# A change to a kernel

A Trainium2 kernel in Tile. Each change is traced through the code before it is run; then its result is given, and at the end why.

## The inputs

From the reference program:

~~~python
D_MODEL = 1024
BATCH = 1
SEQ = 128
DEPTH = 2
DEC_BATCH = 1
DEC_SEQ = 512
PAST_LEN = 128
GRID_W = 64
EPS = 1e-6
CHUNK = 64
SHORT_CONV = 3
N_EVEN = (DEPTH + 1) // 2
N_ODD = DEPTH // 2
HY_W = D_MODEL // 2
HY_ORDER = 2
HY_EMB = 33
HY_BANDS = (HY_EMB - 1) // 2
HY_FILTER_HIDDEN = 64
HY_TARGET = 1e-2
HY_FAST = 0.3
HY_SLOW = 1.5
M_HEADS = 4
M_DH = (D_MODEL // 2) // M_HEADS
M_W = M_HEADS * M_DH
EV_CONV = 3 * HY_W + 2 * M_W
EV_PROJ = EV_CONV + 2 * M_W + 4 * M_HEADS
EV_OUT_IN = HY_W + M_W
SSD_INNER = 2 * D_MODEL
SSD_HEADDIM = 64
SSD_HEADS = SSD_INNER // SSD_HEADDIM
SSD_GROUPS = 8
SSD_HPG = SSD_HEADS // SSD_GROUPS
SSD_STATE = 128
SSD_CONV_DIM = SSD_INNER + 2 * SSD_GROUPS * SSD_STATE
OD_PROJ = SSD_INNER + SSD_CONV_DIM + 2 * SSD_HEADS
FFN_HIDDEN = -(-8 * D_MODEL // (3 * 256)) * 256
kernel_name = "hybrid_hyena_mlstm_ssd_prefix_diffusion_step"
~~~

The reference program's inputs, by name, type and shape:

~~~text
x_prompt: float32 [1, 128, 1024]
x_sample: float32 [1, 512, 1024]
state_mlstm_C: float32 [1, 1, 2, 4, 128, 128]
state_mlstm_n: float32 [1, 1, 2, 4, 128]
state_mlstm_m: float32 [1, 1, 2, 4]
state_ssd: float32 [1, 1, 2, 32, 64, 128]
c: float32 [1, 1024]
c_ctx: float32 [1024]
mod_w: float32 [2, 1024, 6144]
mod_b: float32 [2, 6144]
norm1_g: float32 [2, 1024]
norm2_g: float32 [2, 1024]
ffn_w1: float32 [2, 1024, 2816]
ffn_w3: float32 [2, 1024, 2816]
ffn_w2: float32 [2, 2816, 1024]
final_g: float32 [1024]
ev_in_w: float32 [1, 1024, 3600]
ev_conv_w: float32 [1, 3, 2560]
ev_conv_b: float32 [1, 2560]
hy_w1: float32 [1, 33, 64]
hy_b1: float32 [1, 64]
hy_w2: float32 [1, 64, 64]
hy_b2: float32 [1, 64]
hy_w3: float32 [1, 64, 2048]
hy_freq: float32 [1, 64]
hy_bias: float32 [1, 2, 512]
m_gate_b: float32 [1, 16]
m_norm_g: float32 [1, 512]
ev_out_w: float32 [1, 1024, 1024]
od_in_w: float32 [1, 1024, 6208]
od_conv_w: float32 [1, 3, 4096]
od_conv_b: float32 [1, 4096]
ssd_dt_bias: float32 [1, 2, 32]
ssd_A_log: float32 [1, 2, 32]
ssd_D: float32 [1, 32]
ssd_norm_g: float32 [1, 2048]
od_out_w: float32 [1, 2048, 1024]
~~~

## The kernel

This version passes the check below. Parts that the changes do not touch are left out, as marked.

~~~python
import numpy as np
import concourse.bass as bass
import concourse.tile as tile
from concourse import mybir
F32 = mybir.dt.float32
F32R = mybir.dt.float32r
BF16 = mybir.dt.bfloat16
AF = mybir.ActivationFunctionType
ALU = mybir.AluOpType
T = 640
NC = 128
TA = 384
# ... lines 13 to 19 left out
WT = ("wraw", "whi", "wlo", "wraw", "whi", "wlo", "wraw")
# ... lines 21 to 31 left out
NPL = 12
# ... lines 33 to 35 left out
NR = 8
# ... lines 37 to 51 left out
WG = 4
PAIRS = (0, 4, 1, 5, 2, 6, 3, 7)
CHUNKS = ((0, 6), (6, 12), (12, 18), (18, 22))
# ... lines 55 to 57 left out
def units(tiles):
# ... lines 59 to 68 left out
def layout(P):
    P = {k: np.asarray(v) for k, v in P.items()}
    A = {}
# ... lines 72 to 84 left out
    w13, w2, w2q = [], [], []
# ... lines 86 to 96 left out
def parts(x64):
# ... lines 98 to 100 left out
    hi = b.astype(np.uint32).view(np.float32).reshape(x.shape)
# ... lines 102 to 131 left out
def even_layout(P, A, ng, modb):
# ... lines 133 to 135 left out
    wg = np.zeros((1024, 128), np.float32)
# ... lines 137 to 155 left out
    fl = [hy_feats(512, i) for i in lat]
# ... lines 157 to 195 left out
def odd_layout(P, A):
    w = P["od_in_w"][0]
    z, xs, B, C = (weight_tiles(w[:, a:b]) for a, b in ((0, 2048), (2048, 4096), (4096, 5120), (5120, 6144)))
# ... lines 199 to 236 left out
    A.update(selq=selq, selv=selv, onq=onq, onv=onv, dmask=dm, ind=ind, gm=gm)
class Kern:
    def __init__(self, tc, I, O):
        self.tc, self.nc, self.I, self.O = tc, tc.nc, I, O
    def build(self):
        tc = self.tc
        with tc.tile_pool(name="const", bufs=1) as cp, \
             tc.tile_pool(name="w", bufs=1) as wp, \
             tc.tile_pool(name="hbuf", bufs=1) as hp, \
             tc.tile_pool(name="tmp", bufs=1) as tp, \
             tc.tile_pool(name="dram", bufs=1, space=bass.MemoryType.DRAM) as dp:
# ... lines 248 to 250 left out
            rp = tc.tile_pool(name="root", bufs=1, side="right", reuse_waits="tile")
# ... lines 252 to 254 left out
            with self.psum("o", mm=3, aux=3, md=2):
                last = self.odd()
            with self.psum("g", mm=3, aux=3, md=0):
                self.ffn(1, last)
                rp.__exit__(None, None, None)
                self.xp.__exit__(None, None, None)
    def psum(self, name, **bufs):
        self.psb = bufs
        return self.PsumPhase(self, name)
    class PsumPhase:
        def __init__(self, k, name):
            self.k, self.pool = k, k.tc.tile_pool(name="ps" + name, bufs=1, space=bass.MemoryType.PSUM,
                                                  reuse_waits="tile")
        def __enter__(self):
            self.k.pp = self.pool.__enter__()
        def __exit__(self, *a):
            return self.pool.__exit__(*a)
    def tick(self, n=1):
        for _ in range(n):
            while self.bg:
                try:
                    next(self.bg[0])
                    break
                except StopIteration:
                    self.bg.pop(0)
    def settle(self):
        while self.bg and self.open:
            self.tick()
    def even(self):
        nc, tc, I = self.nc, self.tc, self.I
        right = dict(bufs=1, side="right", reuse_waits="tile")
        cvp = tc.tile_pool(name="cv", bufs=1, reuse_waits="tile")
        self.cv = cvp.__enter__()
        with tc.tile_pool(name="mat", **right) as matp:
            with tc.tile_pool(name="qkv", **right) as vp:
# ... lines 290 to 296 stand in the diff
                    get = self.stream(I["evw"])
                    with tc.manual_schedule(engines={mybir.EngineType.PE}):
                        for c in START:
                            if c == "g":
                                get(0), get(8)
                            else:
                                next(gens[c])
                    h2 = self.h2
                    self.filter_loads(fp, self.mu[:, 0:1])
                    self.load_mats(matp, self.hL[LM].bitcast(F32)[:, 0:1])
                    f = self.filter(fp, h2)
                    for _ in f:
                        pass
                    self.bg.append(self.mod(0, (2, 3, 4, 5), fp, self.mu[:, 0:1]))
                    self.conv_pads(self.cv, 1)
                    self.mid = True
                    self.mlstm_in(vp, get)
                    self.mid = False
                    self.tick(99)
                    self.settle()
                with self.psum("m", **PM), tc.tile_pool(name="ml", **right) as mp:
                    self.mlstm(mp)
                    self.z = [None] * 4
                    self.hyena_in(get, range(HB), "mm")
                    self.tick(99)
            with self.psum("h", fw=4, iv=3, md=1), tc.tile_pool(name="hy", **right) as yp:
# ... lines 323 to 328 left out
                self.get = self.stream(I["evow"], NE)
# ... lines 330 to 380 left out
        self.U, self.nconv = [], 0
# ... lines 382 to 386 left out
    def load_mats(self, p, after=None):
        nc, I = self.nc, self.I
# ... lines 389 to 397 left out
    def load_inv(self, p, m, after=None):
        nc, I = self.nc, self.I
# ... lines 400 to 409 left out
    def split(self, src, h, lo, eng=None):
        self.nc.scalar.activation(h, src, AF.Copy)
        (eng or self.nc.vector).tensor_tensor(lo, src, h.bitcast(F32), op=ALU.subtract)
# ... lines 413 to 415 left out
        nc.scalar.activation(a, ps, AF.Identity, scale=fr, bias=fb)
# ... lines 417 to 429 left out
        self.fl = dict(delta=c[:, 0:512], negt=c[:, 512:524], sgn=c[:, 524:525])
# ... lines 431 to 465 left out
    def filter(self, p, h2):
# ... lines 467 to 470 left out
        tt, pool, add, sub = nc.vector.tensor_tensor, nc.gpsimd.tensor_tensor, ALU.add, ALU.subtract
        fl = lambda v: v.rearrange("p a b -> p (a b)")
        for o, half in [(o, h) for o in range(2) for h in range(2)]:
            acc = self.t(p, (128, 2, 256), "kacc", 1)
            parts_ = []
            for ut in range(2):
# ... lines 477 to 483 left out
                H = self.t(p, (128, 4, 256), "kb", 6, F32R)
                L = self.t(p, (128, 4, 256), "kb", 6, F32R)
# ... lines 486 to 488 left out
            for q in range(4):
                ps = self.ps("aux")
                for f in range(2):
                    for ut in range(2):
                        H, L = parts_[ut]
# ... lines 494 to 508 left out
            H = self.t(p, (128, 2, 256), "kb", 6, F32R)
            L = self.t(p, (128, 2, 256), "kb", 6, F32R)
# ... lines 511 to 522 left out
    def windowed(self, p, h2, o, half, c0, tcol, acc, first):
        nc, f_ = self.nc, self.fl
        fl = lambda v: v.rearrange("p a b -> p (a b)")
        kw = []
        for j in range(2):
            win = self.t(p, (128, 2, 256), "win", 1)
            ps = self.ps("aux")
            for i in range(2):
                F = 2 * j + i
# ... lines 532 to 546 left out
        nc.vector.tensor_tensor(fl(s), fl(kw[0]), fl(kw[1]), op=ALU.add)
        nc.vector.tensor_tensor(fl(kw[1]), fl(kw[0]), fl(kw[1]), op=ALU.subtract)
# ... lines 549 to 551 left out
        ps = self.ps("aux")
# ... lines 553 to 558 left out
    def shifts(self, pool, p, scale=1.0, bias=0.0):
# ... lines 560 to 564 left out
        U = self.U[self.nconv % len(self.U)]
        self.nconv += 1
        src = ((1, 0, p[0][:, 0:128]), (130, 128, p[0][:, 128:384]), (386, 384, p[1][:, 0:256]))
# ... lines 568 to 580 left out
    def hy_forward(self, p, half, o):
        nc = self.nc
        fl = lambda v: v.rearrange("p a b -> p (a b)")
# ... lines 584 to 602 left out
        src = {"a": (aH, aL), "d": (dH, dL)}
        Y = {}
        for par in range(2):
            C, S = self.ps("fw"), self.ps("fw")
# ... lines 607 to 624 left out
        C = self.ps("fw")
# ... lines 626 to 633 left out
        slots = [self.t(p, (128, 256), f"Yc{i}", 2, F32R) for i in range(4)]
# ... lines 635 to 637 left out
    def hy_inverse(self, p, half, o, Y):
        nc = self.nc
        for ci in range(2):
# ... lines 641 to 645 left out
            U, V = self.ps("iv"), self.ps("iv")
# ... lines 647 to 679 left out
        t1, t2, t3, t4 = (v[:, 0:n] for v in tmp)
        nc.vector.tensor_tensor(t1, C, kC, op=ALU.mult)
        nc.vector.tensor_tensor(t2, S, kS, op=ALU.mult)
        nc.vector.tensor_tensor(t3, C, kS, op=ALU.mult)
        nc.vector.tensor_tensor(t4, S, kC, op=ALU.mult)
        nc.gpsimd.tensor_tensor(t3, t3, t4, op=ALU.add)
        if fix:
            nc.vector.tensor_tensor(t3[0:1, 0:fix], t1[0:1, 0:fix], t2[0:1, 0:fix], op=ALU.add)
        nc.gpsimd.tensor_tensor(t1, t1, t2, op=ALU.subtract)
# ... lines 689 to 691 left out
        nc, I = self.nc, self.I
# ... lines 693 to 719 left out
        nc, I = self.nc, self.I
# ... lines 721 to 750 left out
        nc, I = self.nc, self.I
        stt = nc.vector.scalar_tensor_tensor
# ... lines 753 to 760 left out
        nc.scalar.activation(e, e, AF.Exp, scale=-1.0)
# ... lines 762 to 804 left out
        nc, I = self.nc, self.I
# ... lines 806 to 825 left out
    def mlstm(self, p):
        nc, I = self.nc, self.I
        stt = nc.vector.scalar_tensor_tensor
# ... lines 829 to 844 left out
        C = {}
# ... lines 846 to 885 left out
        for c in range(5):
# ... lines 887 to 894 left out
            S = self.ps("aux")
# ... lines 896 to 944 left out
    def odd(self):
        nc, tc, I = self.nc, self.tc, self.I
        right = dict(bufs=1, side="right", reuse_waits="tile")
# ... lines 948 to 951 left out
        with tc.tile_pool(name="yz", **right) as zp:
# ... lines 953 to 956 left out
            with tc.tile_pool(name="gate", **right) as self.gp:
                with tc.tile_pool(name="ssd", **right) as sp:
# ... lines 959 to 965 left out
    def od_out(self, acc, ng, gates):
        nc, tc, I = self.nc, self.tc, self.I
        right = dict(bufs=1, side="right", reuse_waits="tile")
        g1 = self.modA[1, 2]
        with tc.tile_pool(name="yk", **right) as kp, tc.tile_pool(name="nrmo", **right) as self.nq:
# ... lines 971 to 1004 left out
    def open_x(self, src):
        self.xp = self.tc.tile_pool(name="xres", bufs=1, reuse_waits="tile")
# ... lines 1007 to 1010 left out
    def load_x(self, src, after=None):
# ... lines 1012 to 1015 left out
    def ssd(self, p, acc):
        nc, I = self.nc, self.I
        stt = nc.vector.scalar_tensor_tensor
        get = self.stream(I["odw"], NPL)
        fl = lambda v: v.rearrange("p a b -> p (a b)")
# ... lines 1021 to 1036 left out
        QT, VT = self.ssd_dt(p, k, pd)
        i0 = 8
        for g in range(8):
            if g % 4 == 0:
                LT, RV, R = self.ssd_rows(p, k, QT, VT, g // 4)
# ... lines 1042 to 1060 left out
    def ssd_gate(self, get, i0, g, acc):
        nc, p = self.nc, self.gp
        for b in range(2):
# ... lines 1064 to 1068 left out
            hb = self.shifts(p, pr, 0.5)
# ... lines 1070 to 1080 left out
    def ssd_dt(self, p, k, pr):
        nc = self.nc
        q = [t[:, j] for t in [self.t(self.zp, (128, 2, T), f"yz{3 + i}") for i in range(4)] for j in range(2)]
        v, ab, e, rst = q[0:4]
# ... lines 1085 to 1091 left out
        nc.scalar.activation(e, ab, AF.Exp, scale=-1.0)
# ... lines 1093 to 1099 left out
        V = e
# ... lines 1101 to 1116 left out
        ps = self.ps("aux")
# ... lines 1118 to 1125 left out
        ps = self.ps("aux")
# ... lines 1127 to 1137 left out
    def ssd_rows(self, p, k, QT, VT, s):
        nc = self.nc
        LT = []
        RV = self.t(p, (128, T), "RV", 1, F32R)
        selq = self.t(p, (128, 2, 2, 128), "S0", 1, F32R)
        nc.gpsimd.dma_start(selq, self.I["selq"])
        for d in range(3):
            src, sel, on, out = (VT, k["selv"][:, s], k["onv"], RV)
            if d < 2:
                out = self.t(p, (128, T), f"LT{d}", 1, F32R)
                src, sel, on = QT, selq[:, s, d], k["onq"][:, d:d + 1]
# ... lines 1149 to 1153 left out
        R = []
# ... lines 1155 to 1162 left out
    def ssd_group(self, p, k, g, cv, LT, RV, R, idb, mkb):
        nc, I = self.nc, self.I
        stt = nc.vector.scalar_tensor_tensor
        fl = lambda v: v.rearrange("p a b -> p (a b)")
# ... lines 1167 to 1179 left out
        S = {}
        s0 = self.t(p, (128, 2, 256), "S0", 1)
# ... lines 1182 to 1197 left out
        E, W, EA = {}, {}, {}
# ... lines 1199 to 1269 left out
    def ps(self, tag="mm"):
        if tag == "ab":
            self.flip = not self.flip
            tag = ("mm", "aux")[self.flip]
        return self.pp.tile([128, 512], F32, name=tag, tag=tag, bufs=self.psb[tag])
    def hb(self, x, k, n=T):
        return self.t(self.hp, (128, 644), f"h{x}{k}", 1, F32R)[:, 0:n]
    def t(self, pool, shape, tag, bufs=1, dt=F32):
        return pool.tile(list(shape), dt, name=tag, tag=tag, bufs=bufs)
    def consts(self, p):
        nc, cp, I = self.nc, self.cp, self.I
# ... lines 1281 to 1292 left out
        cst = cp.tile([128, 493], F32, name="cst")
        nc.sync.dma_start(cst, I["cst"])
        self.ident = cst[:, 0:128]
        self.ng, self.modb, self.gateb, self.mng, self.evcw, self.hyb = (
            cst[:, 128:208].rearrange("p (a k c) -> p a k c", a=5, c=2),
            cst[:, 208:400].rearrange("p (l v k c) -> p l v k c", l=2, v=6, c=2),
            cst[:, 400:401], cst[:, 401:405], cst[:, 405:485].rearrange("p (b c) -> p b c", c=4),
            cst[:, 485:493].rearrange("p (o c) -> p o c", c=4))
        self.scond = self.t(self.tp, (128, 256), "scond")
# ... lines 1302 to 1308 stand in the diff
        nc = self.nc
        ms = {v: self.cp.tile([128, 8, 2], F32, name=f"mod0_{v}") for v in (0, 1)}
        self.modA[0, 0], self.modA[0, 1] = ms[0], ms[1]
        rs = []
        def load(n, gate=None):
            for _ in range(n):
                i = len(rs)
                p, tag, bufs = slots[i]
                r = self.t(p, (128, 1024), tag, bufs)
                if gate is not None and i < 15:
                    nc.gpsimd.tensor_copy(r[:, 0:1], gate)
                nc.sync.dma_start(r, self.I["mod0"][i // 8, 1 - i // 4 % 2, i % 4])
                rs.append(r)
        load(8)
        def turn(half, v, ps, ev):
            hs = slice(4 * half, 4 * half + 4)
# ... lines 1325 to 1332 left out
        for half in range(2):
            if half:
                load(8, rs[G0][:, 0:1])
            last = None
            for v in (1, 0):
# ... lines 1338 to 1351 left out
                last = v, ps, ev
# ... lines 1353 to 1355 left out
    def mod(self, l, which, pool, after=None):
        nc = self.nc
        def load(i):
            src = self.I["modw"][6 * l + which[i // 8] - 2, i % 8]
            if pool is self.wp:
                return self.raw_unit(src)
            r = self.t(pool, (128, 1024), "modr", MB)
            if after is not None and i < 2:
                nc.gpsimd.tensor_copy(r[:, 0:1], after)
            nc.sync.dma_start(r, src)
            return r
        n = 8 * len(which)
        rs = [load(i) for i in range(1 if pool is self.wp else MB)]
        for i, v in enumerate(which):
# ... lines 1370 to 1386 left out
            src = pt[:, 0:256].rearrange("p (h j c) -> p j h c", h=2, j=4)
# ... lines 1388 to 1406 left out
        self.rb = self.rstd_from(accs, 1.0 / 1024, bits, wide)
        yield
    def rstd_from(self, accs, scale, bits=False, wide=False):
        *_, rb = self.rstd_steps(accs, scale, bits, wide)
        return rb
    def rstd_steps(self, accs, scale, bits, wide=False):
# ... lines 1413 to 1428 left out
        rb = self.t(self.rp or self.nq, (128, T + 4 * wide), "rb", 1)
# ... lines 1430 to 1462 left out
        for _ in range(3):
# ... lines 1464 to 1466 left out
    def norm_0(self, more):
# ... lines 1468 to 1475 left out
        rb = self.rstd_steps(sq[:1], 1.0 / 1024, True)
        next(rb)
        yield
        rb = next(rb)
# ... lines 1480 to 1482 left out
        A, sh = self.modA[0, 1], self.modA[0, 0]
# ... lines 1484 to 1499 left out
    def unit_split(self, src, eng=None):
        r = self.raw_unit(src.rearrange("p k c -> p (k c)"))
        h, lo = [self.t(self.wp, (128, 1024), f"w{x}", 2, F32R) for x in ("hi", "lo")]
        self.split(r, h, lo, eng)
        return h, lo
    def stream(self, src, pool=0):
        nc = self.nc
        have = {}
        def get(i):
            u = i // 8
            if u not in have:
                if len(have) > 1:
                    del have[min(have)]
                have[u] = self.unit_split(src[u], nc.gpsimd if u < pool else None)
            h, lo = have[u]
            j = (i % 8) * 128
            return h[:, j:j + 128], lo[:, j:j + 128]
        return get
    def block(self, get, i0, rh, rl, tag="mm"):
        return self.blocks(get, [(i0, tag)], rh, rl)[0]
    def blocks(self, get, which, rh, rl, ks=None):
        nc = self.nc
        n, T_ = len(rh), rh[0].shape[-1]
        P = [(self.ps(tag)[:, 0:384], self.ps(tag)[:, 0:T_ - 384]) for _, tag in which]
        for k0, k1 in ks or ((0, n),):
            for (i0, _), (pA, pB) in zip(which, P):
                for k in range(k0, k1):
                    h, lo = get(i0 + k)
                    f, l = k == 0, k == n - 1
                    if k == 4 and self.mid:
                        self.tick()
# ... lines 1531 to 1534 left out
                    nc.tensor.matmul(pA, lo, rh[k][:, 0:384], start=False, stop=l)
                    nc.tensor.matmul(pB, lo, rh[k][:, 384:T_], start=False, stop=l)
        self.tick()
        return P
    def ffn(self, l, last):
        nc = self.nc
        g2 = self.modA[l, 5]
        right = dict(bufs=1, side="right", reuse_waits="tile")
        with self.tc.tile_pool(name=f"hT{l}", **right) as hq, self.tc.tile_pool(name=f"fw{l}", **right) as wq:
# ... lines 1544 to 1564 stand in the diff
                        self.residual(d, self.block(get2, 4 * d, uH, uL, "ab"), g2)
                        next(raw)
                    next(raw)
                else:
                    self.nq = fp
                    self.finish(hq, wq, uH, uL, g2)
    def raw_h(self, p, A, sh):
        nc = self.nc
        self.nq = p
        rstd = self.rstd_bc(add=nc.gpsimd.tensor_tensor, sq=(None, ("u", 4)))
        self.hH, self.hL = [], []
        for d in range(8):
            H, L = [self.hb(x, (d + 4) % 8, 642) for x in "HL"]
            nc.scalar.activation(H[:, 640:642], sh[:, d], AF.Copy)
            nc.gpsimd.tensor_tensor(L[:, 640:642], sh[:, d], H[:, 640:642].bitcast(F32), op=ALU.subtract)
            for s, e, c in CLS:
                nc.scalar.activation(H[:, s:e], self.x[d][:, s:e], AF.Copy, scale=A[:, d, c:c + 1])
                nc.vector.scalar_tensor_tensor(L[:, s:e], self.x[d][:, s:e], A[:, d, c:c + 1],
                                               H.bitcast(F32)[:, s:e], op0=ALU.mult, op1=ALU.subtract)
            self.hH.append(H)
            self.hL.append(L)
# ... lines 1586 to 1589 left out
    def norm_quads(self, hq, fp, A, sh, last):
        nc = self.nc
        X = {}
        N = 322
        vec, sub = nc.vector.tensor_tensor, ALU.subtract
        def parts_of(n, p, nms, tag):
            H, L = (self.t(p, (128, n), f"h{x}{tag}", 1, F32R) for x in "HL")
            for i, nm in enumerate(nms):
                X[nm] = tuple(v[:, N * i:N * i + N] for v in (H, L))
# ... lines 1599 to 1602 left out
        def sums(k, b1, b2, P1):
            P3 = parts_of(3 * N, hq, (("T2", k), ("T3", k), ("T4", k)), f"T{k}")
            pool = (vec, nc.gpsimd.tensor_tensor)[k in TQ]
            t = self.t(fp, (128, 1024), "wg", WG)
            pool(t[:, z], b2[:, z], b1[:, z], op=ALU.add)
            vec(b1[:, z], b1[:, z], b1[:, a], op=sub)
            vec(t[:, a], b2[:, z], b1[:, z], op=ALU.add)
            vec(t[:, 2 * N:3 * N], b2[:, a], t[:, a], op=sub)
            self.split(t[:, a], P3[0][:, a], P3[1][:, a])
            self.split(b1[:, z], P1[0][:, z], P1[1][:, z])
            self.split(t[:, z2], P3[0][:, z2], P3[1][:, z2], nc.gpsimd if k in TS else None)
        for k in range(4):
            b = []
            for d in (k, k + 4):
                tt = self.t(fp, (128, 2 * N), f"nt{k % 2}", 2)
                nc.gpsimd.tensor_copy(tt.rearrange("p (h n) -> p h n", n=N)[:, :, 0:2],
                                      sh[:, d].unsqueeze(1).to_broadcast([128, 2, 2]))
                last(d)
                for s, e, o, c in ((0, 128, 2, 0), (128, 320, 2, 1), (320, 640, 4, 1)):
                    if SC(d, s):
                        nc.scalar.activation(tt[:, s + o:e + o], self.x[d][:, s:e], AF.Copy, scale=A[:, d, c:c + 1])
# ... lines 1624 to 1627 left out
                b.append(tt)
            b1, b2 = b
            P1 = parts_of(2 * N, hq, (("B11", k), ("T1", k)), f"B{k}")
            P2 = parts_of(2 * N, self.hp, (("B21", k), ("B22", k)), f"{k + 4}")
            self.split(b1[:, a], P1[0][:, a], P1[1][:, a])
            self.split(b2, *P2, nc.gpsimd if k in TB else None)
            if k >= DQ:
                sums(*late)
            late = k, b1, b2, P1
            if not DQ:
                sums(*late)
        if DQ:
# ... lines 1640 to 1805 stand in the diff
    def finish(self, p, wq, uH, uL, g2):
        nc = self.nc
        g = self.ng[:, 4, :, 0:1]
        n = len(uH)
        W = []
        for i in range(4):
            r = self.raw_unit(self.I["w2"][1, i])
            W.append([self.t(*((wq, (128, 1024), f"w{x}f{1 - i}", 1) if i < 2 else (self.wp, (128, 1024), "w" + x, 2)),
                             F32R) for x in ("hi", "lo")])
            self.split(r, *W[i])
        for gi, (s, e) in enumerate(GRP):
            accs = []
            o2 = [self.t(p, (128, 2, e - s), f"h{'HL'[gi]}T{i}") for i in range(4)]
            out = lambda d: o2[d // 2][:, d % 2]
            for d in range(8):
                q = self.ps("ab")[:, 0:e - s]
                for k in range(n):
                    c = 128 * (d % 2 * n + k)
                    h, lo = (v[:, c:c + 128] for v in W[d // 2])
                    nc.tensor.matmul(q, h, uH[k][:, s:e], start=k == 0, stop=False)
                    nc.tensor.matmul(q, h, uL[k][:, s:e], start=False, stop=False)
                    nc.tensor.matmul(q, lo, uH[k][:, s:e], start=False, stop=k == n - 1)
                x = self.x[d][:, s:e]
                for a, b in SEGS:
                    if s <= a < e:
                        self.residual_part(d, q, s, a, b, g2)
                t = self.t(p, (128, 644), f"h{'HL'[d % 2]}B{d // 2}")[:, s:e]
# ... lines 1833 to 1835 left out
                else:
                    accs.append(t)
                if d in XG[gi]:
                    nc.scalar.activation(out(d), x, AF.Copy, scale=g[:, d])
            rb = self.rstd_grp(p, accs, s, e)
            for d in range(8):
                if d in XG[gi]:
                    nc.gpsimd.tensor_tensor(out(d), out(d), rb[1], op=ALU.mult)
                else:
                    nc.vector.scalar_tensor_tensor(out(d), self.x[d][:, s:e], g[:, d], rb[0], op0=ALU.mult,
# ... lines 1846 to 1848 left out
                elif d % 2:
                    nc.sync.dma_start(self.O["y"][:, d - 1:d + 1, s:e], o2[d // 2])
    def rstd_grp(self, p, accs, s, e):
        nc = self.nc
        n = (e - s) // 128
        pc = self.ps("ab")
        for b in range(n):
            for i, a in enumerate(accs):
# ... lines 1857 to 1864 left out
                                ri.unsqueeze(2).to_broadcast([128, n, 128]), op=ALU.mult)
        q = self.ps("ab")
        for b in range(n):
            nc.tensor.matmul(q[:, 128 * b:128 * b + 128], self.ones, dg[:, 128 * b:128 * b + 128],
                             start=True, stop=True)
        rb = self.t(self.nq, (128, 644), "nt0", 2)[:, 0:e - s]
        nc.scalar.activation(rb, q[:, 0:e - s], AF.Copy)
        return q[:, 0:e - s], rb
    def residual_part(self, d, q, o, s, e, g):
# ... lines 1874 to 1886 stand in the diff
    with tile.TileContext(nc, schedule_with_timeline_sim=True) as tc:
        Kern(tc, I, O).build()
    r = run_bass_kernel_spmd(nc, [{"in_" + k: v for k, v in A.items()}], core_ids=[0])
    return unpack({k: r.results[0]["out_" + k] for k in OUTS})
def unpack(R):
    y = R["y"].transpose(1, 0, 2).reshape(1024, T).T
    C = R["mC"].transpose(0, 2, 1, 3)[None, None]
    f = np.ascontiguousarray
    return (f(y[None, :128]), f(y[None, 128:]), f(C[..., :128]), f(C[..., 128]), R["m"].reshape(1, 1, 2, 4),
            f(R["sS"].reshape(8, 2, 128, 4, 64).transpose(1, 0, 3, 4, 2).reshape(1, 1, 2, 32, 64, 128)))
~~~

## The check

Each version is built for the chip and then run in the instruction-level simulator with its race detector on. The run must end, and the outputs must be finite and agree with the reference within bounds. A version can fail by a data race, a semaphore race, a deadlock, NaN or inf, wrong values, a read of memory that it has not written, or a refusal by the build. The simulator fills memory that was never written with NaN and refuses most reads of bytes that still belong to an earlier tile. Tile gives a tile its slot at its first write; tiles of one tag take their slots in the order in which the code first writes them, while other ready work may be reordered; a deadlock over slots is found when the kernel is built.

## Change 1, to the kernel above

~~~diff
--- before.py
+++ after.py
@@ -290,7 +290,7 @@
                 with self.psum("s", **PS), tc.tile_pool(name="filt", **right) as fp:
                     a, b, sq = self.consts(vp)
                     self.nq = vp
-                    m = self.mod_0([(self.wp, t, 3 if t == "wraw" else 2) for t in WT] +
+                    m = self.mod_0([(self.wp, t, 4 if t == "wraw" else 2) for t in WT] +
                                    [(fp, "kb", 6)] * 6 + [(fp, "modr", MB)] * 2 + [(fp, "kb", 6)])
                     gens = dict(m=m, s=self.sines(fp, a, b), r=self.norm_0(sq))
                     next(m)
@@ -1302,7 +1302,7 @@
         nc.scalar.activation(self.scond, cond, AF.Silu)
         return a, b, [q4[:, 3 * T:4 * T], self.t(p, (128, T), "gates")]
     def raw_unit(self, src, n=1024):
-        r = self.t(self.wp, (128, 1024), "wraw", 3)[:, 0:n]
+        r = self.t(self.wp, (128, 1024), "wraw", 4)[:, 0:n]
         self.nc.sync.dma_start(r, src)
         return r
     def mod_0(self, slots):
@@ -1544,21 +1544,7 @@
             with self.tc.tile_pool(name=f"ffn{l}", **right) as fp:
                 X = self.norm_quads(hq, fp, self.modA[l, 4], self.modA[l, 3], last)
                 get2 = self.stream(self.I["w2"][l])
-                hid = lambda j: self.hidden(fp, wq, self.I["w13"][l, j], X, j == 0, j % 2, int(j % 6 in (0, 2, 5)))
-                h = hid(0)
-                for c, (j0, j1) in enumerate(CHUNKS[:3]):
-                    U, h = self.hidden_quads(fp, wq, hid, j0, h)
-                    for e in range(4):
-                        self.pair_block(fp, wq, self.I["w2q"][l, c, e], U, e, g2)
-                uH, uL = [], []
-                for j in range(18, 22):
-                    h = h if j == 18 else hid(j)
-                    H, L = [self.hb(x, j - 18) for x in "HL"]
-                    for i, v in enumerate(h):
-                        q = slice(320 * i, 320 * i + 320)
-                        self.split(v[:, 2:322], H[:, q], L[:, q])
-                    uH.append(H)
-                    uL.append(L)
+                uH, uL = self.run_units(l, fp, wq, X, g2)
                 if l == 0:
                     raw = self.raw_h(fp, self.modA[1, 1], self.modA[1, 0])
                     for d in range(8):
@@ -1640,166 +1626,109 @@
             sums(*late)
         next(rstd)
         return X
-    def hidden_quads(self, p, wq, hid, j, ahead):
-        U = {}
+    def run_units(self, l, p, wq, X, g):
+        I = self.I
+        U, T4, last, right = {}, [], [], {}
+        hid = lambda j: HiddenTile(self, p, wq, I["w13"][l, j], X, j, j == 0)
+        units = [hid(0)]
+        for c in range(3):
+            units += [hid(6 * c + m) for m in range(1, 7)]
+            units += [PairBlock(self, p, wq, I["w2q"][l, c, e], U, e, g) for e in range(4)]
+        units += [hid(j) for j in (19, 20, 21)]
+        units[0].load()
+        units[1].load()
+        for step in PREP:
+            units[0].prep(step)
+        units[0].prep_own()
+        units[0].products_first()
+        with self.tc.manual_schedule():
+            for i, u in enumerate(units):
+                prev = units[i - 1] if i else None
+                nxt = units[i + 1] if i + 1 < len(units) else None
+                late = nxt and not (u.hidden and nxt.hidden)
+                extra = self.hidden_parts(p, wq, units, i, U, T4, last)
+                for n, product in enumerate(SLOTS):
+                    if i:
+                        u.product(product)
+                    if n < 2 and prev:
+                        prev.tail(n)
+                    if i and n:
+                        u.read(n - 1)
+                    if nxt:
+                        for step in (EARLY, LATE)[late].get(n, ()):
+                            nxt.prep(step)
+                    if i and n == 1:
+                        u.prep_own()
+                    if n == 2 and i + 2 < len(units):
+                        units[i + 2].load()
+                    for f in extra.get(n, ()):
+                        f()
+            u.tail(0)
+            u.tail(1)
+        last += self.last_parts(units[-1])
+        return [v[0] for v in last], [v[1] for v in last]
+    def last_parts(self, u):
+        H, L = [self.hb(x, u.j - 18) for x in "HL"]
+        for i, v in enumerate((u.a, u.b)):
+            q = slice(320 * i, 320 * i + 320)
+            self.split(v[:, 2:322], H[:, q], L[:, q])
+        return [(H, L)]
+    def hidden_parts(self, p, wq, units, i, U, T4, last):
+        u, prev = units[i], units[i - 1]
+        if not i or not u.hidden:
+            return {}
         N = 320
-        pool, sub = self.nc.gpsimd.tensor_tensor, ALU.subtract
+        if u.j > 18:
+            t = prev if u.j > 19 else [v for v in units if v.hidden and v.j == 18][0]
+            return {5: [lambda: last.extend(self.last_parts(t))]}
+        pool, sub, add = self.nc.gpsimd.tensor_tensor, ALU.subtract, ALU.add
         both = lambda v, n: v[:, 0:2 * n].rearrange("p (h n) -> p h n", n=n)[:, :, n - N:n]
-        t4 = self.t(p, (128, 2 * N), "t4")
-        def put(k, nms, v, dst, i=0):
+        m = (u.j - 1) % 6 + 1
+        k = (m - 1) // 2
+        tiles = {v.j: v for v in units if v.hidden}
+        even = tiles[u.j - 1 if m % 2 else u.j - 2]
+        a, b = even.a, even.b
+        t1 = a[:, 324:644]
+        def put(nms, v, dst, i=0, eng=None):
             n = len(nms)
             dst = [d[:, N * i:N * (i + n)] for d in dst]
-            self.split(both(v, 322) if n == 2 else v, *(both(d, N) if n == 2 else d for d in dst))
+            self.split(both(v, 322) if n == 2 else v, *(both(d, N) if n == 2 else d for d in dst), eng)
             for i, nm in enumerate(nms):
                 U[nm, k] = tuple(d[:, N * i:N * i + N] for d in dst)
         hb = lambda i: [self.hb(x, i) for x in "HL"]
         us = lambda: [self.t(p, (128, T), "u", 4, F32R) for _ in "HL"]
         fs = lambda i: [self.t(wq, (128, 1024), f"w{x}f{i}", 1, F32R) for x in ("hi", "lo")]
-        for k in range(3):
-            a, b = hid(j + 2 * k) if k else ahead
-            t1 = a[:, 324:644]
-            pool(t1, b[:, 2:322], a[:, 2:322], op=sub)
-            f = hb(3 * k) if k < 2 else fs(0)
-            put(k, ("B11", "T1"), a, f)
-            a2, b2 = hid(j + 2 * k + 1)
-            b21, b22, t3, t2 = a2[:, 2:322], b2[:, 2:322], a2[:, 324:644], b2[:, 324:644]
-            pool(t3, b22, b[:, 2:322], op=ALU.add)
-            if k < 2:
-                put(k, ("B21", "T3"), a2, us() if k else hb(1))
-            else:
-                put(k, ("B21",), b21, f, 2)
-            pool(t2, b22, t1, op=ALU.add)
-            if k < 2:
-                put(k, ("B22", "T2"), b2, us() if k else hb(2))
-            t5 = t4[:, N * k:N * k + N] if k < 2 else b21
-            pool(t5, b21, t2, op=sub)
-        ahead = hid(j + 6)
-        f = fs(1)
-        put(2, ("B22", "T2"), b2, f)
-        put(2, ("T3",), t3, f, 2)
-        g = [self.t(p, (128, 1024), "wg", WG, F32R) for _ in "HL"]
-        self.split(t4, *(v[:, 0:2 * N] for v in g))
-        self.split(t5, *(v[:, 2 * N:3 * N] for v in g))
-        for i in range(3):
-            U["T4", i] = tuple(v[:, N * i:N * i + N] for v in g)
-        return U, ahead
-    def quad_parts(self, src, n, where, e):
-        nc = self.nc
-        vec, sub = nc.vector.tensor_tensor, ALU.subtract
-        r1, r2 = [self.raw_unit(src[i], 2 * n) for i in range(2)]
-        W = {}
-        def put(v, nms, pool, tag, bufs, eng=None):
-            w = n * len(nms)
-            h, lo = (self.t(pool, (128, 512 * len(nms)), *(("wg", WG) if tag == "g" else ("w" + x + tag, bufs)), F32R)
-                     for x in ("hi", "lo"))
-            self.split(v, h[:, 0:w], lo[:, 0:w], eng)
-            for i, nm in enumerate(nms):
-                c = slice(n * i, n * i + n)
-                W[nm] = h[:, c], lo[:, c]
-        v = self.pp.tile([128, 1024], F32, name="sw", tag="sw", bufs=1)[:, 0:2 * n]
-        put(r1, ("A11", "A12"), *where[0])
-        a, b = slice(0, n), slice(n, 2 * n)
-        vec(v[:, a], r2[:, b], r1[:, a], op=sub)
-        vec(v[:, b], r2[:, b], r2[:, a], op=sub)
-        put(v, ("S3", "S1"), *where[1])
-        vec(v[:, a], r1[:, a], v[:, b], op=sub)
-        vec(v[:, b], r1[:, b], v[:, a], op=sub)
-        put(v, ("S2", "S4"), *where[2])
-        put(r2[:, a], ("A22",), *e, nc.gpsimd)
-        return W
-    def quad_product(self, W, X, K, i, P, first, ks=None):
-        nc = self.nc
-        a, b = (("A11", "B11"), ("A12", "B21"), ("S4", "B22"), ("S2", "T2"), ("S3", "T3"), ("S1", "T1"),
-                ("A22", "T4"))[i]
-        for k in ks or range(K):
-            h, lo = (v[:, 128 * k:128 * k + 128] for v in W[a])
-            xh, xl = X[b, k]
-            for j, (w, x) in enumerate(((h, xh), (h, xl), (lo, xh))):
-                nc.tensor.matmul(P, w, x, start=first and k == j == 0, stop=k == K - 1 and j == 2,
-                                 skip_group_check=not first)
-    def pair_block(self, p, wq, src, U, e, g):
-        nc = self.nc
-        n, N = 384, 320
-        vec, add, copy = nc.vector.tensor_tensor, ALU.add, lambda o, v: nc.scalar.activation(o, v, AF.Copy)
-        W = self.quad_parts(src, n, ((self.wp, "", 2), (p, "g", WG), (self.wp, "", 2)), (p, "e", 1))
-        A, C, D = [self.ps("ab")[:, 0:N] for _ in range(3)]
-        c11, c21, c22, _ = [v[:, 322 * i:322 * i + N] for v in [self.t(p, (128, 644), "nt1", 2) for _ in range(2)]
-                            for i in range(2)]
-        put = lambda i, P, *fl: self.quad_product(W, U, 3, i, P, *fl)
-        put(0, A, True)
-        copy(c11, A)
-        put(4, C, True)
-        copy(c22, C)
-        put(3, A, False)
-        copy(c21, A)
-        put(1, D, True)
-        vec(c11, c11, D, op=add)
-        for a, b, c in ((0, 128, 0), (128, N, 1)):
-            self.residual_part(2 * e, c11, 0, a, b, g)
-        put(5, A, False)
-        vec(c22, c22, A, op=add)
-        put(6, C, False)
-        vec(c21, c21, C, op=add)
-        self.tick()
-        put(2, A, False)
-        self.residual_part(2 * e, A, N, N, T, g)
-        nc.scalar.activation(c22, c22, AF.Copy, scale=g[:, 2 * e + 1, 1:2])
-        nc.gpsimd.tensor_tensor(self.x[2 * e + 1][:, N:T], self.x[2 * e + 1][:, N:T], c22, op=add)
-        for a, b, c in ((0, 128, 0), (128, N, 1)):
-            self.residual_part(2 * e + 1, c21, 0, a, b, g)
-        self.tick()
-    def hidden(self, p, wq, src, X, first, n, f):
-        nc = self.nc
-        N = 322
-        pool, vec, add = nc.gpsimd.tensor_tensor, nc.vector.tensor_tensor, ALU.add
-        stt, mul, copy = nc.vector.scalar_tensor_tensor, ALU.mult, lambda o, v: nc.scalar.activation(o, v, AF.Copy)
-        W = self.quad_parts(src, 512, ((self.wp, "", 2), (p, "g", WG), (wq, f"f{f}", 1)), (p, "e", 1))
-        rb1, rb2 = self.rb[:, 0:N], self.rb[:, N:2 * N]
-        a, b = [self.t(p, (128, 2 * N), f"nt{n}", 2) for _ in range(2)]
-        s0, u3, s1, c22 = [v[:, N * i:N * i + N] for v in (a, b) for i in range(2)]
-        put = lambda i, P, *fl: self.quad_product(W, X, 4, i, P, *fl)
-        A, C, D = [self.ps("ab")[:, 0:N] for _ in range(3)]
-        if first:
-            E, F = [self.ps("ab")[:, 0:N] for _ in range(2)]
-            for ks in ((0,), (1,), (2,), (3,)):
-                for i, P in ((0, A), (1, D), (2, E), (4, C), (6, F)):
-                    put(i, P, True, ks)
-        else:
-            put(0, A, True)
-        copy(s0, A)
-        if not first:
-            put(4, C, True)
-        copy(c22, C)
-        put(3, A, False)
-        copy(u3, A)
-        if not first:
-            put(1, D, True)
-        vec(s0, s0, D, op=add)
-        pool(s0, s0, rb1, op=mul)
-        put(5, A, False)
-        vec(c22, c22, A, op=add)
-        if not first:
-            put(6, C, False)
-        vec(u3, u3, C, op=add)
-        if first:
-            vec(u3, u3, F, op=add)
-        nc.scalar.activation(s0[:, 2:130], s0[:, 2:130], AF.Silu, bias=s0[:, 0:1])
-        nc.scalar.activation(s0[:, 130:N], s0[:, 130:N], AF.Silu, bias=s0[:, 1:2])
-        pool(c22[:, 2:N], c22[:, 2:N], rb2[:, 2:N], op=mul)
-        pool(u3[:, 2:N], u3[:, 2:N], rb1[:, 2:N], op=mul)
-        if first:
-            copy(s1, E)
-            vec(s1, s1, A, op=add)
-            pool(s1, s1, rb2, op=mul)
-        else:
-            put(2, A, False)
-            vec(s1, A, rb2, op=mul)
-        self.tick()
-        nc.scalar.activation(s1[:, 2:N], s1[:, 2:N], AF.Silu, bias=s1[:, 1:2])
-        stt(s0[:, 2:130], u3[:, 2:130], u3[:, 0:1], s0[:, 2:130], op0=add, op1=mul)
-        stt(s0[:, 130:N], u3[:, 130:N], u3[:, 1:2], s0[:, 130:N], op0=add, op1=mul)
-        stt(s1[:, 2:N], c22[:, 2:N], c22[:, 1:2], s1[:, 2:N], op0=add, op1=mul)
-        return a, b
+        if m % 2:
+            def first():
+                even.f = hb(3 * k) if k < 2 else fs(0)
+                put(("B11", "T1"), a, even.f)
+            return {2: [lambda: pool(t1, b[:, 2:322], a[:, 2:322], op=sub)], 5: [first]}
+        a2, b2 = prev.a, prev.b
+        b21, b22, t3, t2 = a2[:, 2:322], b2[:, 2:322], a2[:, 324:644], b2[:, 324:644]
+        if k == 0:
+            T4[:] = [self.t(p, (128, 2 * N), "t4")]
+        t5 = T4[0][:, N * k:N * k + N] if k < 2 else b21
+        def sums():
+            pool(t3, b22, b[:, 2:322], op=add)
+            pool(t2, b22, t1, op=add)
+        five = lambda: pool(t5, b21, t2, op=sub)
+        if k < 2:
+            return {2: [sums], 4: [five],
+                    5: [lambda: put(("B22", "T2"), b2, us() if k else hb(2))],
+                    6: [lambda: put(("B21", "T3"), a2, us() if k else hb(1))]}
+        def mid():
+            five_src = T4[0]
+            T4.append([self.t(p, (128, 1024), "wg", WG, F32R) for _ in "HL"])
+            self.split(five_src, *(v[:, 0:2 * N] for v in T4[1]), self.nc.gpsimd)
+        def rest():
+            f = fs(1)
+            put(("B22", "T2"), b2, f)
+            put(("T3",), t3, f, 2)
+        def end():
+            self.split(t5, *(v[:, 2 * N:3 * N] for v in T4[1]), self.nc.gpsimd)
+            for i in range(3):
+                U["T4", i] = tuple(v[:, N * i:N * i + N] for v in T4[1])
+        return {1: [mid], 2: [sums], 3: [lambda: put(("B21",), b21, even.f, 2)], 4: [five], 5: [rest], 6: [end]}
     def residual(self, d, p, g):
         for s, e in SEGS:
             self.residual_part(d, *((p[0], 0) if s < TA else (p[1], TA)), s, e, g)
@@ -1874,13 +1803,170 @@
         c = 0 if s == 0 else 1
         self.nc.vector.scalar_tensor_tensor(self.x[d][:, s:e], q[:, s - o:e - o], g[:, d, c:c + 1],
                                             self.x[d][:, s:e], op0=ALU.mult, op1=ALU.add)
+SLOTS = (0, 5, 3, 2, 4, 1, 6)
+PREP = ("S31", "H31", "L31", "S24", "HA", "LA", "H24", "L24")
+EARLY = {0: ("S31",), 1: ("H31",), 2: ("HA", "L31", "S24"), 3: ("H24", "LA"), 4: ("L24",)}
+LATE = {0: ("S31",), 2: ("HA",), 3: ("LA",), 4: ("H31",), 5: ("L31", "S24"), 6: ("H24", "L24")}
+OPERANDS = (("A11", "B11"), ("A12", "B21"), ("S4", "B22"), ("S2", "T2"), ("S3", "T3"), ("S1", "T1"), ("A22", "T4"))
+class Unit:
+    def load(self):
+        self.r = [self.k.raw_unit(self.src[i], 2 * self.n) for i in range(2)]
+    def pair(self, where):
+        pool, tag, bufs = where
+        h, lo = (self.k.t(pool, (128, 1024), "wg" if tag == "g" else "w" + x + tag, bufs, F32R) for x in ("hi", "lo"))
+        return h[:, 0:2 * self.n], lo[:, 0:2 * self.n]
+    def prep(self, step):
+        k, n = self.k, self.n
+        nc = k.nc
+        vec, sub, copy = nc.vector.tensor_tensor, ALU.subtract, lambda o, v: nc.scalar.activation(o, v, AF.Copy)
+        a, b = slice(0, n), slice(n, 2 * n)
+        r1, r2 = self.r
+        if step == "S31":
+            self.v = k.pp.tile([128, 1024], F32, name="sw", tag="sw", bufs=1)[:, 0:2 * n]
+            vec(self.v[:, a], r2[:, b], r1[:, a], op=sub)
+            vec(self.v[:, b], r2[:, b], r2[:, a], op=sub)
+        elif step == "S24":
+            vec(self.v[:, a], r1[:, a], self.v[:, b], op=sub)
+            vec(self.v[:, b], r1[:, b], self.v[:, a], op=sub)
+        elif step[0] == "H":
+            i = ("HA", "H31", "H24").index(step)
+            h, lo = self.pair(self.where[i])
+            copy(h, self.v if i else r1)
+            self.W[step[1:]] = h, lo
+            for x, nm in enumerate((("A11", "A12"), ("S3", "S1"), ("S2", "S4"))[i]):
+                self.W[nm] = h[:, n * x:n * x + n], lo[:, n * x:n * x + n]
+        else:
+            h, lo = self.W[step[1:]]
+            vec(lo, r1 if step == "LA" else self.v, h.bitcast(F32), op=sub)
+    def prep_own(self):
+        h, lo = (self.k.t(self.p, (128, 512), "w" + x + "e", 1, F32R)[:, 0:self.n] for x in ("hi", "lo"))
+        self.k.split(self.r[1][:, 0:self.n], h, lo, self.k.nc.gpsimd)
+        self.W["A22"] = h, lo
+    def banks(self):
+        self.A, self.C, self.D = [self.k.ps("ab")[:, 0:self.N] for _ in range(3)]
+    def product(self, i, bank=None, first=None, ks=None):
+        if i == 0 and bank is None:
+            self.banks()
+        if bank is None:
+            bank, first = {1: self.D, 5: self.C, 2: self.C}.get(i, self.A), i in (0, 5, 1)
+        a, b = OPERANDS[i]
+        for k in ks or range(self.K):
+            h, lo = (v[:, 128 * k:128 * k + 128] for v in self.W[a])
+            xh, xl = self.X[b, k]
+            for j, (w, x) in enumerate(((h, xh), (h, xl), (lo, xh))):
+                self.k.nc.tensor.matmul(bank, w, x, start=first and k == j == 0, stop=k == self.K - 1 and j == 2,
+                                        skip_group_check=not first)
+class PairBlock(Unit):
+    hidden, n, N, K = False, 384, 320, 3
+    def __init__(self, k, p, wq, src, U, e, g):
+        self.k, self.p, self.src, self.X, self.e, self.g, self.W = k, p, src, U, e, g, {}
+        two = [(wq, "f2", 1), (p, "g", WG)]
+        self.where = (k.wp, "", 2), two[e % 2], two[1 - e % 2]
+    def read(self, n):
+        k, N = self.k, self.N
+        nc = k.nc
+        vec, copy = nc.vector.tensor_tensor, lambda o, v, **kw: nc.scalar.activation(o, v, AF.Copy, **kw)
+        if n == 0:
+            self.c11, self.c12, self.c22, _ = [v[:, 322 * i:322 * i + N] for v in
+                                               [k.t(self.p, (128, 644), "nt1", 2) for _ in range(2)]
+                                               for i in range(2)]
+            copy(self.c11, self.A)
+        elif n == 1:
+            copy(self.c22, self.C)
+        elif n == 2:
+            copy(self.c12, self.A)
+        elif n in (3, 4):
+            c, d, bank = ((self.c12, 2 * self.e, self.C), (self.c22, 2 * self.e + 1, self.A))[n - 3]
+            vec(c, c, bank, op=ALU.add)
+            copy(c, c, scale=self.g[:, d, 1:2])
+            nc.gpsimd.tensor_tensor(k.x[d][:, N:T], k.x[d][:, N:T], c, op=ALU.add)
+        elif n == 5:
+            vec(self.c11, self.c11, self.D, op=ALU.add)
+            for a, b in ((0, 128), (128, N)):
+                k.residual_part(2 * self.e, self.c11, 0, a, b, self.g)
+    def tail(self, n):
+        if n == 0:
+            for a, b in ((0, 128), (128, self.N)):
+                self.k.residual_part(2 * self.e + 1, self.A, 0, a, b, self.g)
+class HiddenTile(Unit):
+    hidden, n, N, K = True, 512, 322, 4
+    def __init__(self, k, p, wq, src, X, j, first):
+        self.k, self.p, self.src, self.X, self.j, self.first, self.W = k, p, src, X, j, first, {}
+        g, f = (p, "g", WG), (wq, f"f{(j + 2) % 3}", 1)
+        self.where = ((k.wp, "", 2),) + (((wq, "f2", 1), g) if j % 6 == 1 and j > 1 else (g, f))
+    def tiles(self):
+        N = self.N
+        self.a, self.b = [self.k.t(self.p, (128, 2 * N), f"nt{self.j % 2}", 2) for _ in range(2)]
+        self.s0, self.c22, self.s1, self.u3 = [v[:, N * i:N * i + N] for v in (self.a, self.b) for i in range(2)]
+        self.rb1, self.rb2 = self.k.rb[:, 0:N], self.k.rb[:, N:2 * N]
+    def products_first(self):
+        nc = self.k.nc
+        vec, pool, add, mul = nc.vector.tensor_tensor, nc.gpsimd.tensor_tensor, ALU.add, ALU.mult
+        copy = lambda o, v: nc.scalar.activation(o, v, AF.Copy)
+        self.banks()
+        self.tiles()
+        A, C, D = self.A, self.C, self.D
+        E, F = [self.k.ps("ab")[:, 0:self.N] for _ in range(2)]
+        for ks in ((0,), (1,), (2,), (3,)):
+            for i, P in ((0, A), (1, D), (5, C), (4, E), (6, F)):
+                self.product(i, P, True, ks)
+        copy(self.s0, A)
+        copy(self.c22, C)
+        self.product(3, A, False)
+        copy(self.s1, A)
+        self.product(2, C, False)
+        vec(self.s1, self.s1, C, op=add)
+        pool(self.s1, self.s1, self.rb2, op=mul)
+        copy(self.u3, E)
+        vec(self.u3, self.u3, A, op=add)
+        pool(self.c22, self.c22, self.u3, op=add)
+        vec(self.u3, self.u3, F, op=add)
+        vec(self.u3, self.u3, self.rb1, op=mul)
+        vec(self.s0, self.s0, D, op=add)
+        pool(self.s0, self.s0, self.rb1, op=mul)
+        pool(self.c22, self.c22, self.rb2, op=mul)
+        nc.scalar.activation(self.s1[:, 2:], self.s1[:, 2:], AF.Silu, bias=self.s1[:, 1:2])
+    def read(self, n):
+        nc = self.k.nc
+        vec, pool, add, mul = nc.vector.tensor_tensor, nc.gpsimd.tensor_tensor, ALU.add, ALU.mult
+        copy = lambda o, v: nc.scalar.activation(o, v, AF.Copy)
+        if n == 0:
+            self.tiles()
+            copy(self.s0, self.A)
+        elif n == 1:
+            copy(self.c22, self.C)
+        elif n == 2:
+            copy(self.s1, self.A)
+        elif n == 3:
+            vec(self.s1, self.s1, self.C, op=add)
+            pool(self.s1, self.s1, self.rb2, op=mul)
+        elif n == 4:
+            vec(self.c22, self.c22, self.A, op=add)
+            pool(self.c22, self.c22, self.rb2, op=mul)
+        elif n == 5:
+            vec(self.s0, self.s0, self.D, op=add)
+            pool(self.s0, self.s0, self.rb1, op=mul)
+            nc.scalar.activation(self.s1[:, 2:], self.s1[:, 2:], AF.Silu, bias=self.s1[:, 1:2])
+    def tail(self, n):
+        nc = self.k.nc
+        s0, u3, s1, c22 = self.s0, self.u3, self.s1, self.c22
+        stt, add, mul = nc.vector.scalar_tensor_tensor, ALU.add, ALU.mult
+        if n == 0:
+            if not self.first:
+                nc.vector.tensor_tensor(u3, self.A, self.rb1, op=mul)
+            nc.scalar.activation(s0[:, 2:130], s0[:, 2:130], AF.Silu, bias=s0[:, 0:1])
+            nc.scalar.activation(s0[:, 130:], s0[:, 130:], AF.Silu, bias=s0[:, 1:2])
+        else:
+            stt(s1[:, 2:], c22[:, 2:], c22[:, 1:2], s1[:, 2:], op0=add, op1=mul)
+            stt(s0[:, 2:130], u3[:, 2:130], u3[:, 0:1], s0[:, 2:130], op0=add, op1=mul)
+            stt(s0[:, 130:], u3[:, 130:], u3[:, 1:2], s0[:, 130:], op0=add, op1=mul)
 OUTS = {"y": (128, 8, T), "mC": (2, 128, 4, 129), "m": (2, 4, 1), "sS": (8, 2, 128, 256)}
 LOG1P = [1.9999999998090066, 0.6666667902642579, 0.39998711247295526, 0.2862020740003985, 0.2139856057602502, 0.24393907875435622]
 def kernel(**inputs):
     import concourse.bacc as bacc
     from concourse.bass_utils import run_bass_kernel_spmd
     A = layout(inputs)
-    nc = bacc.Bacc("TRN2", target_bir_lowering=False, num_devices=1)
+    nc = bacc.Bacc("TRN2", target_bir_lowering=False, num_devices=1, dynamic_dma_scratch_size=4096)
     I = {k: nc.dram_tensor("in_" + k, v.shape, mybir.dt.from_np(v.dtype), kind="ExternalInput").ap()
          for k, v in A.items()}
     O = {k: nc.dram_tensor("out_" + k, s, F32, kind="ExternalOutput").ap() for k, s in OUTS.items()}
~~~

### Trace

1. The hunks in order.
 - `mod_0` slots and `raw_unit`: tag `wraw` goes from 3 to 4 bufs of (128,1024) F32, one more 4 KiB per partition.
 - `ffn`: the `hid` / `hidden_quads` / `pair_block` loop becomes `run_units`.
 - `hidden_quads`, `quad_parts`, `quad_product`, `pair_block` and `hidden` are replaced by `run_units`, `last_parts` and `hidden_parts`. The order is interleaved under `manual_schedule()`, with tags `t4`, `wg`, `u`, `wXf0`/`wXf1` and `hX0..3`.
 - New `Unit`, `PairBlock` and `HiddenTile`: tags `wraw`, `sw`, `wg`, `wX`, `wXe`, `wXf0..2`, `nt0`/`nt1`, and PSUM `mm`/`aux`.
 - `Bacc(...)` gains `dynamic_dma_scratch_size=4096`.

2. Space. `wraw` adds 4 KiB per partition. The Trainium skill's SBUF page counts 16 KiB of descriptor scratch per partition; a scratch of 4096 gives back more than `wraw` takes, if the number is bytes per partition. The total cannot be formed from the printed lines. Growth is small, so no refusal follows.

3. `wraw`, 4 slots, 2 per unit. Units 0 and 1 load before the loop. Iteration i loads unit i+2 at n=2. Unit i's raws are last read by `u.prep_own()` at n=1 (its other preps ran in iteration i-1), so two slots are free. For i=0, `units[0].prep_own()` runs before the loop. This closes.

4. Does `S24` overwrite `v` before S3/S1 are split out? EARLY has S31 at 0, H31 at 1, L31 then S24 at 2. LATE has H31 at 4, L31 then S24 at 5. Both splits precede S24. Names agree: H31 gives ("S3","S1") and H24 gives ("S2","S4"), with the same arithmetic as the removed `quad_parts`. Tag `sw` has one slot; the next unit's S31 comes one iteration after this unit's L24. Closed by the EARLY and LATE tables.

5. Weight slots. SLOTS is (0,5,3,2,4,1,6), so the 31 pair is last read at n=4, the 24 pair at n=3, A at n=5 and A22 at n=6.
 - `wg`, 4 slots: in iteration hid(2), hid(2)'s 31 pair and hid(3)'s pair (n=1) fill it. In hid(6), `mid` takes T4's pair at n=1 beside hid(6)'s own. Pair 0 then puts 31 in `f2` at n=4 (hid(6)'s 24 pair left it at n=3) and 24 in `wg` at n=6 (freed at n=4).
 - Pair 1 takes `wg` at n=4, freed at n=3. Pair 3 hands `f2` and `wg` on to hid(7). T4's last read is pair 3's n=6.
 - `f0`: hid(4)'s 24 pair ends in iteration 4, and `first` writes `fs(0)` in iteration 5. `f1`: hid(5)'s ends in iteration 5 at n=3, and `rest` writes in iteration 6.
 These weight tags close.

6. PSUM banks. A, C, D are written at n=0, n=1 and n=5, alternating over three `mm` and three `aux`. The previous A is read in `tail(0)` at n=0, within its own slot while the new A uses another. Unit 0's five banks are read before the loop. No new Pool instruction has a PSUM operand: its operands are `r`, `rb`, `nt`, `t4` and split tiles, all in SBUF. This closes.

7. `nt0` and `nt1`, two slots each. `HiddenTile.tiles` asks for `[... f"nt{self.j % 2}", 2) for _ in range(2)]`, so one hidden tile takes both slots of its parity: hid(0) has both `nt0` slots as a, b; hid(1) has both `nt1`; hid(2) needs both `nt0`. How long does hid(0) live?
 - Iteration 1 (u=hid(1), m=1): `even = tiles[0]`. At n=2 Pool writes `t1` into hid(0).a from hid(0).b; at n=5 `put(("B11","T1"), a, ...)` reads a.
 - Iteration 2 (u=hid(2), m=2): `even = tiles[u.j - 2]`, hid(0) again. `sums` is `pool(t3, b22, b[:, 2:322])` and `pool(t2, b22, t1)`, reading hid(0).b and then hid(0).a. It stands at `{2: [sums], ...}`, so n=2.

8. When does hid(2) first write `nt0`? In the loop, `if i and n: u.read(n - 1)` calls `read(0)` at n=1, which runs `self.tiles()` and `copy(self.s0, self.A)`. That is one slot position before `sums`. Both `nt0` slots still hold hid(0) there, each with a later read. The copy can only start after `sums`.

9. Could `sums` simply run first, being on another engine? Its data need hid(1)'s `tail(1)`, issued at n=1, so the data allow it. But Pool's own order must be followed. `with self.tc.manual_schedule():` names no engine, unlike the earlier use with `engines={mybir.EngineType.PE}`, so the written order is taken to hold on all of them. In iteration 2:
 - ACT at n=1: `copy(s0, A)`, then hid(3)'s H31 copy, then the activation in `prep_own`'s `split`.
 - Pool: the subtract of `prep_own`'s `split` (n=1), then `sums` (n=2).
 The Pool subtract reads `h`, which `prep_own`'s ACT copy writes. That copy sits behind `copy(s0, A)` on ACT, which waits for `sums`, which sits behind the subtract on Pool. With the written order held on both engines, nothing in either stream overtakes. This is a cycle.

10. Is there an escape through another slot? hid(2) may take either slot, but b's last read is the first instruction of `sums` and a's is the second; both come after the subtract. Norm tiles (`nt{k % 2}`) ended earlier and add no slot. hid(3) against hid(1) in `nt1`: at iteration 2, `put(("B21", "T3"), a2, ...)` at n=6 is the last read and hid(3) writes in iteration 3, so that parity closes. Only the even tiles overlap, in every chunk (hid(8) against hid(6), and so on).

11. Remaining places. `u` has 4 slots, two pairs per chunk, taken at k=1; the reads end with that chunk's pair blocks. `hb(0..3)` are rewritten after those reads as well. `last_parts` takes hid(18), hid(19) and hid(20) at n=5, and hid(21) after the loop; hid(20)'s `nt0` tiles follow hid(18)'s read in hid(19)'s iteration. These close.

12. Weighing. The one fault is certain: hid(2)'s first write to `nt0` needs a slot that hid(0) gives up only at `sums`, which is written later and locked behind work waiting on the same ACT stream. It does not depend on timing and is met before any result exists, at the first FFN. Tile finds deadlocks over slots while building. The forecast is a deadlock.

Verdict before the run: it deadlocks (chance of passing: 4 in 100).

### Result

The version deadlocked.

~~~text
DeadlockException: Deadlock detected!
Tile hH4_10575 (needed by I-10577, InstActivation from kernel.py::1564) is waiting for a slot of tag 'hH4' (without tag= or offset=, a tile's tag is its name) of pool 'hbuf' (bufs=1); all of that tag's slots are held by hH4_5834.
Tile hH5_10614 (needed by I-10616, InstActivation from kernel.py::1564) is waiting for a slot of tag 'hH5' (without tag= or offset=, a tile's tag is its name) of pool 'hbuf' (bufs=1); all of that tag's slots are held by hH5_5922.
Tile hH6_10660 (needed by I-10662, InstActivation from kernel.py::1564) is waiting for a slot of tag 'hH6' (without tag= or offset=, a tile's tag is its name) of pool 'hbuf' (bufs=1); all of that tag's slots are held by hH6_6022.
Tile hH7_10700 (needed by I-10702, InstActivation from kernel.py::1564) is waiting for a slot of tag 'hH7' (without tag= or offset=, a tile's tag is its name) of pool 'hbuf' (bufs=1); all of that tag's slots are held by hH7_6121.
Tile wraw_6558 (needed by I-6559, InstDMACopy from kernel.py::1306) is waiting for a slot of tag 'wraw' (without tag= or offset=, a tile's tag is its name) of pool 'w' (bufs=4); all of that tag's slots are held by wraw_6349, wraw_6420, wraw_6422, wraw_6556.
Tile nt0_6527 (needed by I-6529, InstActivation from kernel.py::1932) is waiting for a slot of tag 'nt0' (without tag= or offset=, a tile's tag is its name) of pool 'ffn0' (bufs=2); all of that tag's slots are held by nt0_6231, nt0_6232.
If the tiles on a line above must be live at the same time, raise bufs= for their tag or give some of them another tag.
  line 1973, in kernel: with tile.TileContext(nc, schedule_with_timeline_sim=True) as tc:
~~~

## Trying a fix

Steps 7 to 9 found it: nt0_6527, wanted by I-6529, is hid(2)'s first tile; nt0_6231 and nt0_6232 are hid(0)'s. The late `sums` at key 2 is the fault. It must follow `prev.tail(1)` and precede `u.read(0)`. The `wraw` and `hH4` to `hH7` waits are downstream.

~~~diff
--- before.py
+++ after.py
@@ -1653,4 +1653,7 @@
                     if n < 2 and prev:
                         prev.tail(n)
+                    if n == 1:
+                        for f in extra.get("sums", ()):
+                            f()
                     if i and n:
                         u.read(n - 1)
@@ -1714,5 +1717,5 @@
         five = lambda: pool(t5, b21, t2, op=sub)
         if k < 2:
-            return {2: [sums], 4: [five],
+            return {"sums": [sums], 4: [five],
                     5: [lambda: put(("B22", "T2"), b2, us() if k else hb(2))],
                     6: [lambda: put(("B21", "T3"), a2, us() if k else hb(1))]}
@@ -1729,5 +1732,5 @@
             for i in range(3):
                 U["T4", i] = tuple(v[:, N * i:N * i + N] for v in T4[1])
-        return {1: [mid], 2: [sums], 3: [lambda: put(("B21",), b21, even.f, 2)], 4: [five], 5: [rest], 6: [end]}
+        return {"sums": [sums], 1: [mid], 3: [lambda: put(("B21",), b21, even.f, 2)], 4: [five], 5: [rest], 6: [end]}
     def residual(self, d, p, g):
         for s, e in SEGS:
~~~

`sums` now follows the `tail(1)` that makes its inputs and precedes the next even tile's first write, so both `nt0` slots are free for every k and chunk. It also stands before `prep_own`, so the Pool and ACT orders form no cycle. No tile or byte is added. The other tags recount without an overlap in written order. What remains is a fault the deadlock hid, such as the smaller DMA scratch or a left-out line. Chance of passing: 77 in 100.

The patched version passed the check.

The run confirms that moving `sums` cures the fault, though the patched version was not run on a chip. The first try's "must" asks too much: "precede `u.read(0)`" suffices, but written order forces only its first line (`t3`) to stand before `u.prep_own()`, since the ACT copy can wait for Pool and needs one slot; the second slot is first written in `u.read(2)`, at n=3, after the old place of `t2`. Given up is `sums` running behind `prep_own`'s subtract and, for the third pair, behind `mid`. Both returns with `sums` are mended; no run tested either alone.

## Why change 1 failed

The message gives the waits: a tile waits while all slots of its tag are held. Such a wait becomes a deadlock when the order that is kept puts the last use of every holder behind work that needs the waiting write. Before the change the loop wrote the `t3` and `t2` lines before calling the next `hid`, so the readers of an even tile came before the next even tile's first write.

On a chip. The build stops while the instructions are being ordered, so no program exists and nothing reaches a chip.

The trace in hindsight. Steps 7 to 9 decided it. Step 8, "The copy can only start after `sums`", is false: the copy needs one slot, and the first line of `sums` (`t3`) is the last read of hid(0).b, so it alone frees one. Step 6's list "its operands are `r`, `rb`, `nt`, `t4` and split tiles" omits `k.x[d]`, which `PairBlock.read` also passes to Pool. Its bank counts for the first FFN rest on left-out lines; 3 and 3 are printed only for phases "o" and "g", and only `ffn(1)` is printed inside "g". Step 2 counts only `wraw`: `f"f{(j + 2) % 3}"` also adds an `f2` pair in `wq`, two more tiles of 4 KiB per partition, so its "Growth is small" leaves out 8 KiB; the patched version passes with them. Step 9 assumed that an argument-free `manual_schedule()` binds every engine; the stop fits that. Step 3's `wraw` tag did wait, as a consequence of the cycle, and the pass of the patched version bears this out.

To carry over. When a loop is interleaved under a manual schedule, compare each tile's first write with the last reads of the tiles holding its tag's slots, and follow the written order of every engine that the schedule binds, together with the data dependencies between them, for a path that leads back from the last read to the waiting write.
